# Two-layer network of gated FFNs, attention, gated linear attention and pooling

A Trainium2 kernel in Tile, and a series of changes to it. Each change is traced through the code, then its result is given.

The kernel runs two layers over 256 tokens held as two row tiles of 128; each layer is a gated FFN, a mixer (attention, gated linear attention, pooling) and a second gated FFN, each followed by a layer norm. The large weights stream from HBM on the sync queue and are split by ACT and DVE into high and low F32R parts, so `mm3` forms each of their products from three matmuls on PE. Python generators interleave the two row tiles: `ffn_steps` yields 33 times per row tile, and `ffn` advances the two by counts. PSUM holds eight one-bank tiles (two `acc`, one `g` and one `tr` per row tile), and SBUF tiles rotate through tagged slots. Semaphores generated from the tracked reads and writes of each tile order the engines.

## The inputs

The reference program's inputs, by name, type and shape:

~~~text
x: float32 [1, 256, 1024]
ln_g: float32 [2, 3, 1024]
ln_b: float32 [2, 3, 1024]
ffn_wg: float32 [2, 2, 1024, 2816]
ffn_wu: float32 [2, 2, 1024, 2816]
ffn_wd: float32 [2, 2, 2816, 1024]
w_in: float32 [2, 1024, 2344]
w_out: float32 [2, 1024, 1024]
cmp_pe: float32 [2, 2, 32, 64]
cmp_w1: float32 [2, 2, 2048, 64]
cmp_w2: float32 [2, 2, 64, 64]
pool_w: float32 [2, 4, 64, 64]
pool_scale: float32 [2, 256]
gla_wa2: float32 [2, 16, 128]
gla_ba: float32 [2, 128]
gla_norm_g: float32 [2, 256]
~~~

## The kernel

This version passes the check below.

~~~python
from contextlib import ExitStack
import numpy as np
import concourse.bass as bass
import concourse.tile as tile
from concourse import mybir
import concourse._compat as _compat
def _warn_once_fixed(msg, *args, **kwargs):
    pass
_compat.warn_once_per_call_stack = _warn_once_fixed
_compat.log.warn_once_per_call_stack = _warn_once_fixed
bass.log.warn_once_per_call_stack = _warn_once_fixed
F32 = mybir.dt.float32
F32R = mybir.dt.float32r
BF16 = mybir.dt.bfloat16
U8 = mybir.dt.uint8
AF = mybir.ActivationFunctionType
ALU = mybir.AluOpType
AX = mybir.AxisListType
L = 2
D = 1024
DFF = 2816
NCH = DFF // 256
ALPHA = (2.0 * L) ** 0.25
LN_EPS = 1e-5
RMS_EPS = 1e-6
BIG = 1e30
GELU_C = 0.7978845608028654
POOL_WINDOWS = (2, 4, 8, 16)
W3 = 296
LEAD = 3
AHEAD = 1
WARM = ((7, 512), (4, 128))
WIN_ORDER = (3, 0, 1, 2, 4)
ORDER = ("g0 k0 g1 q0 k1 c v0 a0 a0 a0 a0 q1 v1 a0 r1 a0 a1 a1 r0 a1 a1 a1 a1 a1 a1 a1 a1 s "
         "p0 l0 w0 w0 w0 p1 w0 w1 l1 w1 w0 w1 w1 w1")
TAGS = {
    "b2": (("c0", "c1", "qm"), 4),
    "b1": (("zr", "sq", "pl", "c2", "gr", "kv"), 3),
    "b05": (("c3", "az", "mn", "gaT", "qt", "kt", "kq"), 6),
    "P": (("P",), 3),
    "pT": (("pT",), 3),
}
def build(ctx, tc, d):
    nc = tc.nc
    PE, ACT, DVE, POOL = nc.tensor, nc.scalar, nc.vector, nc.gpsimd
    cst = ctx.enter_context(tc.tile_pool(name="cst", bufs=1))
    wp = ctx.enter_context(tc.tile_pool(name="wp", bufs=1))
    act = ctx.enter_context(tc.tile_pool(name="act", bufs=1))
    mix = ctx.enter_context(tc.tile_pool(name="mix", bufs=2))
    psum = ctx.enter_context(tc.tile_pool(name="psum", bufs=2, space=bass.MemoryType.PSUM))
    X = []
    ACT.preload_act_table_set("silu_and_others")
    ident = cst.tile([128, 128], F32, name="ident")
    nc.sync.dma_start(out=ident, in_=d["ident"])
    def load_x(t, h):
        if h == 0:
            X.append(act.tile([128, D], F32, name=f"x{t}"))
        s = slice(h * 512, (h + 1) * 512)
        nc.sync.dma_start(out=X[t][:, s], in_=d["x"][0, t * 128:(t + 1) * 128, s])
    def const(name, shape, dt=F32):
        c = cst.tile(shape, dt, name=name)
        nc.sync.dma_start(out=c, in_=d[name])
        return c
    identb = cst.tile([128, 128], BF16, name="identb")
    caub = cst.tile([128, 128], BF16, name="caub")
    mask0 = caub[:, None, :].to_broadcast([128, 4, 128])
    glam = cst.tile([128, 128], U8, name="glam")
    K = {}
    def late_constants():
        for nm, shape in (("cmask", [128, 2, 16]), ("mask8", [128, 8]), ("hmask", [128, 4]),
                          ("band", [128, 4, 128]), ("bandp", [128, 2, 4, 16])):
            K[nm] = const(nm, shape)
        for nm, dst in (("cau", caub), ("glam", glam)):
            tl = mix.tile([128, 128], F32, name=nm + "f", tag="b2", bufs=4)
            nc.sync.dma_start(out=tl, in_=d[nm])
            DVE.tensor_copy(out=dst, in_=tl)
        DVE.tensor_copy(out=identb, in_=ident)
    warmed = []
    last_pe = [None]
    def warm_up():
        for n, w in WARM[len(warmed):][:1]:
            warmed.append(bank("acc", 1) if not warmed else warmed[0])
            for i in range(n):
                last_pe[0] = PE.matmul(warmed[0][:, :w], zw[:, 0:128], zw[:, :w], start=True, stop=True)
    zw = mix.tile([128, 512], BF16, name="zw", tag="b2", bufs=4)
    DVE.memset(zw, 0.0)
    ones = cst.tile([128, 64], F32, name="ones")
    POOL.memset(ones, 1.0)
    mhalf = cst.tile([128, 4], F32, name="mhalf")
    POOL.memset(mhalf, -0.5)
    ksh = cst.tile([128, 2, 2, 256], F32R, name="ksh")
    ksl = cst.tile([128, 2, 2, 256], F32R, name="ksl")
    vbd = []
    ats = []
    for t in range(2):
        vbd.append(cst.tile([128, 2, 2, 64], F32, name=f"vbd{t}"))
        a = cst.tile([128, 4, 128], F32, name=f"at{t}")
        POOL.memset(a, 0.0)
        ats.append(a)
    zA = cst.tile([128, 8, 16, 4], F32, name="zA")
    zB = cst.tile([128, 8, 16, 4], F32, name="zB")
    grep = cst.tile([128, 4, 2, 16], F32, name="grep")
    POOL.memset(grep, 0.0)
    units = []
    def halves(src, w):
        units.append([(a, w) for a in src])
    for l in range(L):
        def ffn_units(f):
            def down(c):
                halves([d["wd"][l, f, (2 * c + h) * 128:(2 * c + h + 1) * 128, :] for h in range(2)], 1024)
            for c in range(NCH):
                for q in range(2):
                    halves([d["wgu"][l, f, c, 2 * q + h] for h in range(2)], 1024)
                if c:
                    down(c - 1)
            down(NCH - 1)
        ffn_units(0)
        for c in WIN_ORDER:
            for q in range(2):
                if c == 3:
                    halves([d["win3"][l, 2 * q + h] for h in range(2)], 2 * W3)
                else:
                    halves([d["win"][l, min(c, 3), 2 * q + h] for h in range(2)], 1024)
        for q in range(4):
            halves([d["wout"][l, (2 * q + h) * 128:(2 * q + h + 1) * 128, :] for h in range(2)], 1024)
        ffn_units(1)
    made = []
    last_dma = [None]
    x1_after = []
    def split_half(src, w, parts=1, between=None):
        raw = wp.tile([128, 1024], F32, name="raw", bufs=3)
        wh = wp.tile([128, 1024], F32R, name="wh", bufs=8)
        wl = wp.tile([128, 1024], F32R, name="wl", bufs=8)
        for i in range(parts):
            s = slice(i * w // parts, (i + 1) * w // parts)
            last_dma[0] = nc.sync.dma_start(out=raw[:, s], in_=src[:, s])
            if between:
                between[i]()
            ACT.activation(out=wh[:, s], in_=raw[:, s], func=AF.Copy)
            DVE.tensor_sub(out=wl[:, s], in0=raw[:, s], in1=wh[:, s].bitcast(F32))
        return wh, wl
    def split_weights(n):
        while len(made) < min(n, len(units)):
            made.append([split_half(src, w) for src, w in units[len(made)]])
    pos = [0, 0]
    def unit(t):
        u = pos[t]
        pos[t] += 1
        split_weights(u + 1 + AHEAD)
        return made[u]
    def mm3(ps, xh, xl, wh, wl, start, stop):
        PE.matmul(ps, xh, wh, start=start, stop=False)
        PE.matmul(ps, xh, wl, start=False, stop=False)
        last_pe[0] = PE.matmul(ps, xl, wh, start=False, stop=stop)
    def split(hi, lo, src):
        ACT.activation(out=hi, in_=src, func=AF.Copy)
        DVE.tensor_sub(out=lo, in0=src, in1=hi.bitcast(F32))
    class Bank:
        def __init__(self):
            self.first = None
        def mm(self, out, lhsT, rhs):
            if self.first is None:
                self.first = PE.matmul(out, lhsT, rhs, start=True, stop=False, skip_group_check=True)
            else:
                with tc.issue_after(self.first.ins):
                    PE.matmul(out, lhsT, rhs, start=False, stop=True, skip_group_check=True)
    def bank(kind, t):
        return psum.tile([128, 512], F32, name=f"{kind}{t}", bufs=2 if kind == "acc" else 1)
    def transposes(t, srcs, kind="tr"):
        p = bank(kind, t)
        for i, s in enumerate(srcs):
            last_pe[0] = PE.transpose(p[:, i * 128:(i + 1) * 128], s, ident)
        return p
    XT = [None, None]
    def make_xT(t, qs=(0, 1)):
        if 0 in qs:
            XT[t] = (act.tile([128, 8, 128], F32R, name=f"xh{t}"), act.tile([128, 8, 128], F32R, name=f"xl{t}"))
        xh, xl = XT[t]
        for q in qs:
            p = transposes(t, [X[t][:, (4 * q + i) * 128:(4 * q + i + 1) * 128] for i in range(4)], ("tr", "acc")[q])
            split(xh[:, 4 * q:4 * q + 4, :], xl[:, 4 * q:4 * q + 4, :], p.rearrange("p (a b) -> p a b", a=4))
    lnp = {}
    def ln_params(l, i):
        if (l, i) not in lnp:
            r = []
            for nm in ("ln_g", "ln_b"):
                tl = act.tile([128, D], F32, name="lnp_" + nm)
                src = d[nm][l, i]
                src = bass.AP(tensor=src.tensor, offset=src.offset, ap=[[0, 128], [1, D]])
                (nc.gpsimd if l + i else nc.sync).dma_start(out=tl, in_=src)
                r.append(tl)
            lnp[l, i] = r
        return lnp[l, i]
    def layer_norm(t, accs, l, i):
        g, b = ln_params(l, i)
        x = X[t]
        st = mix.tile([128, 2, 6], F32, name=f"st{t}", bufs=1)
        for h in range(2):
            s = slice(h * 512, (h + 1) * 512)
            DVE.scalar_tensor_tensor(out=x[:, s], in0=x[:, s], scalar=ALPHA, in1=accs[h], op0=ALU.mult, op1=ALU.add)
            DVE.bn_stats(out=st[:, h, :], in_=x[:, s])
        mv = mix.tile([128, 2], F32, name=f"mv{t}", bufs=1)
        DVE.bn_aggr(out=mv, in_=st)
        ve = mix.tile([128, 2], F32, name=f"ve{t}", bufs=1)
        DVE.tensor_scalar(out=ve[:, 0:1], in0=mv[:, 1:2], scalar1=LN_EPS, scalar2=None, op0=ALU.add)
        POOL.tensor_tensor(out=ve[:, 1:2], in0=ve[:, 0:1], in1=mhalf[:, 0:1], op=ALU.pow)
        for h in range(2):
            s = slice(h * 512, (h + 1) * 512)
            DVE.scalar_tensor_tensor(out=x[:, s], in0=x[:, s], scalar=mv[:, 0:1], in1=g[:, s], op0=ALU.subtract,
                                     op1=ALU.mult)
            DVE.scalar_tensor_tensor(out=x[:, s], in0=x[:, s], scalar=ve[:, 1:2], in1=b[:, s], op0=ALU.mult,
                                     op1=ALU.add)
            if (l, i) == (L - 1, 2):
                nc.sync.dma_start(out=d["out"][0, t * 128:(t + 1) * 128, s], in_=x[:, s])
    def ffn_steps(t, l, i):
        xh, xl = XT[t]
        hts, accs = {}, []
        def glu(c):
            ps = bank("g" if c else "acc", t)
            for q in range(2):
                u = unit(t)
                for h in range(2):
                    wh, wl = u[h]
                    for kk in range(2):
                        k = 4 * q + 2 * h + kk
                        s = slice(kk * 512, kk * 512 + 512)
                        mm3(ps, xh[:, k, :], xl[:, k, :], wh[:, s], wl[:, s], k == 0, k == 7)
                        x1_after.append(last_pe[0])
                if q == 0:
                    yield
            sg = act.tile([128, 256], F32, name="sg", bufs=2)
            ACT.activation(out=sg, in_=ps[:, 0:256], func=AF.Silu)
            hh = act.tile([128, 256], F32, name="hh", bufs=2)
            DVE.scalar_tensor_tensor(out=hh, in0=sg, scalar=0.5, in1=ps[:, 256:512], op0=ALU.mult, op1=ALU.mult)
            hts[c] = hh
        def h_T(c):
            hh = hts[c]
            p = transposes(t, [hh[:, 0:128], hh[:, 128:256]])
            hi = act.tile([128, 2, 128], F32R, name="hi", bufs=3)
            lo = act.tile([128, 2, 128], F32R, name="lo", bufs=3)
            split(hi, lo, p[:, 0:256].rearrange("p (a b) -> p a b", a=2))
            hts[c] = (hi, lo)
        def down(c):
            if c == 0:
                accs.extend([bank("acc", t), bank("acc", t)])
            u = unit(t)
            hi, lo = hts.pop(c)
            order = [(kk, h) for kk in range(2) for h in range(2)]
            if c == NCH - 1:
                order.sort(key=lambda o: o[1])
            for kk, h in order:
                wh, wl = u[kk]
                s = slice(h * 512, h * 512 + 512)
                mm3(accs[h], hi[:, kk, :], lo[:, kk, :], wh[:, s], wl[:, s],
                    c == 0 and kk == 0, c == NCH - 1 and kk == 1)
        for c in range(NCH):
            yield from glu(c)
            yield
            if c == NCH - 1:
                h_T(c)
            if c:
                down(c - 1)
            if c < NCH - 1:
                h_T(c)
            if c:
                yield
        down(NCH - 1)
        layer_norm(t, accs, l, i)
        if (l, i) != (L - 1, 2):
            make_xT(t)
        yield
    def layer_small(l):
        s = {}
        q = nc.gpsimd if l else nc.sync
        def ld(nm, shape, src):
            tl = cst.tile(shape, F32, name="s_" + nm)
            q.dma_start(out=tl, in_=src)
            s[nm] = tl
        ld("wa2", [128, 128], d["wa2"][l])
        ld("cols", [128, 3], d["cols"][l])
        ng = d["gla_norm_g"][l]
        ld("ng", [128, 256], bass.AP(tensor=ng.tensor, offset=ng.offset, ap=[[0, 128], [1, 256]]))
        ld("pe", [128, 2, 8, 4], d["pe"][l])
        ld("w1", [128, 16, 128], d["w1"][l])
        ld("w2k", [128, 128], d["w2k"][l])
        ld("w2v", [128, 64], d["w2v"][l])
        ld("pw", [128, 2, 128], d["pw"][l])
        return s
    class Mix:
        def __init__(self, l):
            self.l = l
            self.sm = layer_small(l)
            self.t = [dict(), dict()]
    def mt(t, name, shape, dt=F32):
        for tag, (names, n) in TAGS.items():
            if name in names:
                return mix.tile(shape, dt, name=f"{name}{t}", tag=tag, bufs=n)
        return mix.tile(shape, dt, name=f"{name}{t}", bufs=1)
    def win_mm(m, t, n, kind):
        xh, xl = XT[t]
        ps = bank(kind, t)
        for q in range(2):
            u = unit(t)
            for h in range(2):
                wh, wl = u[h]
                for kk in range(2):
                    k = 4 * q + 2 * h + kk
                    s = slice(kk * n, kk * n + n)
                    mm3(ps[:, :n], xh[:, k, :], xl[:, k, :], wh[:, s], wl[:, s], k == 0, k == 7)
        return ps
    def chunk_gates(m, t):
        v, sm = m.t[t], m.sm
        ps = win_mm(m, t, W3, "g")
        grs = v["grs"] = mt(t, "grs", [128, 256])
        c3 = mt(t, "c3", [128, 128])
        ACT.activation(out=c3, in_=ps[:, 168:296], func=AF.Copy)
        if t == 0:
            silu = ACT.activation(out=grs, in_=ps[:, 0:256], func=AF.Silu)
            with tc.issue_after(silu.ins):
                m.table = ACT.preload_act_table_set("natural_log_exp_and_others")
        else:
            gr = mt(t, "gr", [128, 256])
            ACT.activation(out=gr, in_=ps[:, 0:256], func=AF.Copy)
        eg = v["eg"] = mt(t, "eg", [128, 3, 4, 2])
        egf = eg.rearrange("p a b c -> p (a b c)")
        with tc.issue_after(m.table.ins):
            ACT.activation(out=egf, in_=c3[:, 104:128], func=AF.Exp, scale=-1.0)
        DVE.tensor_scalar(out=egf, in0=egf, scalar1=1.0, scalar2=None, op0=ALU.add)
        if t == 1:
            ACT.activation(out=grs, in_=gr, func=AF.Exp, scale=-1.0)
            DVE.tensor_scalar(out=grs, in0=grs, scalar1=1.0, scalar2=None, op0=ALU.add)
            DVE.reciprocal(out=grs, in_=grs)
            POOL.tensor_mul(out=grs, in0=grs, in1=gr)
        POOL.tensor_mul(out=grs, in0=grs, in1=sm["ng"])
        p = transposes(t, [c3])
        gaT = mt(t, "gaT", [128, 128])
        DVE.tensor_copy(out=gaT, in_=p[:, 0:128])
        zp = bank("tr", t)
        PE.matmul(zp[:, 0:128], sm["wa2"], gaT, start=True, stop=True)
        az = mt(t, "az", [128, 128])
        mn = mt(t, "mn", [128, 128])
        ba = sm["cols"][:, 0:1]
        ACT.activation(out=az, in_=zp[:, 0:128], func=AF.Abs, bias=ba)
        DVE.tensor_scalar(out=mn, in0=zp[:, 0:128], scalar1=ba, scalar2=0.0, op0=ALU.add, op1=ALU.min)
        ACT.activation(out=az, in_=az, func=AF.Exp, scale=-1.0)
        ACT.activation(out=az, in_=az, func=AF.Ln, bias=1.0)
        DVE.tensor_sub(out=mn, in0=mn, in1=az)
        bc = mt(t, "bc", [128, 128])
        for c in range(2):
            s = slice(c * 64, c * 64 + 64)
            DVE.tensor_tensor_scan(out=bc[:, s], data0=ones, data1=mn[:, s], initial=0.0, op0=ALU.mult, op1=ALU.add)
        bl = mt(t, "bl", [128, 2])
        DVE.tensor_scalar(out=bl, in0=bc[:, 63:128:64], scalar1=1.0 / 16, scalar2=None, op0=ALU.mult)
        eb = v["eb"] = mt(t, "eb", [128, 128])
        enb = v["enb"] = mt(t, "enb", [128, 128])
        ekh = v["ekh"] = mt(t, "ekh", [128, 128])
        ACT.activation(out=eb, in_=bc, func=AF.Exp, scale=1.0 / 16)
        ACT.activation(out=enb, in_=bc, func=AF.Exp, scale=-1.0 / 16)
        for c in range(2):
            s = slice(c * 64, c * 64 + 64)
            ACT.activation(out=ekh[:, s], in_=bc[:, s], func=AF.Exp, scale=-1.0 / 16, bias=bl[:, c:c + 1])
    def chunk_keys(m, t):
        sm = m.sm
        ps = win_mm(m, t, 512, "acc")
        c0 = mt(t, "c0", [128, 4, 2, 64])
        ACT.activation(out=c0, in_=ps[:, 0:256].rearrange("p (a d) -> p a d", a=4)[:, :, None, :].to_broadcast([128, 4, 2, 64]),
                       func=AF.Copy)
        kv = mt(t, "kv", [128, 256])
        ACT.activation(out=kv, in_=ps[:, 256:512], func=AF.Copy)
        p = transposes(t, [c0[:, i].rearrange("p a d -> p (a d)") for i in range(4)])
        pk = p.rearrange("p (b g c) -> p g b c", b=2, g=2)
        ts = slice(t * 128, (t + 1) * 128)
        split(ksh[:, :, :, ts], ksl[:, :, :, ts], pk)
        p2 = transposes(t, [kv[:, 0:128], kv[:, 128:256]])[:, 0:256].rearrange("p (a b) -> p a b", a=2)
        zr = mt(t, "zr", [128, 8, 8, 4])
        zr5 = zr.rearrange("p a i (k g) -> p a i k g", k=2)
        for g in range(2):
            for par in range(2):
                src = p2[g * 64:(g + 1) * 64].rearrange("p k (i a r) -> p k i a r", a=8, r=2)[:, :, :, :, par]
                dst = zr5[par * 64:(par + 1) * 64, :, :, :, g].rearrange("p a i k -> p k i a")
                DVE.tensor_copy(out=dst, in_=src)
        for ab, z in ((0, zA), (1, zB)):
            DVE.tensor_tensor(out=z[:, :, t * 8:t * 8 + 8, :], in0=zr,
                              in1=sm["pe"][:, ab, :, None, :].to_broadcast([128, 8, 8, 4]), op=ALU.add)
    def compress(m):
        sm = m.sm
        hp = bank("tr", 1)
        for ab, z in ((0, zA), (1, zB)):
            for pp in range(8):
                PE.matmul(hp[:, 0:60], sm["w1"][:, ab * 8 + pp, :], z[:, pp, ab:ab + 15, :].rearrange("p a b -> p (a b)"),
                          start=(ab == 0 and pp == 0), stop=(ab == 1 and pp == 7))
        xg = mt("", "xg", [128, 2, 15])
        for kv in range(2):
            DVE.tensor_copy(out=xg[kv * 64:(kv + 1) * 64],
                            in_=hp[kv * 64:(kv + 1) * 64, 0:60].rearrange("p (i k g) -> p k g i", k=2, g=2)[:, kv])
        gs = mt("", "tg", [128, 2, 15])
        DVE.tensor_mul(out=gs, in0=xg, in1=xg)
        DVE.tensor_scalar(out=gs, in0=gs, scalar1=0.044715, scalar2=1.0, op0=ALU.mult, op1=ALU.add)
        DVE.tensor_mul(out=gs, in0=gs, in1=xg)
        ACT.activation(out=gs, in_=gs, func=AF.Exp, scale=-2.0 * GELU_C)
        DVE.tensor_scalar(out=gs, in0=gs, scalar1=1.0, scalar2=None, op0=ALU.add)
        DVE.reciprocal(out=gs, in_=gs)
        DVE.tensor_mul(out=gs, in0=gs, in1=xg)
        DVE.tensor_copy(out=grep[:, :, :, 0:15], in_=gs[:, None, :, :].to_broadcast([128, 4, 2, 15]))
        kp = bank("tr", 1)
        gflat = grep.rearrange("p a b c -> p (a b c)")
        PE.matmul(kp[:, 0:128], sm["w2k"], gflat, start=True, stop=True)
        kcb = m.kcb = mt("", "kcb", [128, 2, 2, 16], F32R)
        split(kcb[:, :, 0], kcb[:, :, 1], kp[:, 0:32].rearrange("p (a b) -> p a b", a=2))
        vp = bank("tr", 1)
        PE.matmul(vp[:, 0:64], gflat, sm["w2v"], start=True, stop=True)
        vblk = m.vblk = mt("", "vblk", [128, 8, 64])
        DVE.tensor_tensor(out=vblk, in0=vp[:, None, 0:64].to_broadcast([128, 8, 64]),
                          in1=K["mask8"][:, :, None].to_broadcast([128, 8, 64]), op=ALU.mult)
    def chunk_values(m, t):
        v, l = m.t[t], m.l
        eb, enb, ekh = v["eb"], v["enb"], v["ekh"]
        ps = win_mm(m, t, 512, "acc")
        ACT.activation(out=vbd[t], in_=ps[:, 0:256].rearrange("p (b g c) -> p b g c", b=2, g=2), func=AF.Copy)
        c2 = mt(t, "c2", [128, 256])
        DVE.tensor_copy(out=c2, in_=ps[:, 256:512])
        p = transposes(t, [c2[:, 0:128], c2[:, 128:256]])
        gqT, gkT = p[:, 0:128], p[:, 128:256]
        qt = mt(t, "qt", [128, 128])
        kt = mt(t, "kt", [128, 128])
        DVE.tensor_mul(out=qt, in0=gqT, in1=eb)
        DVE.tensor_mul(out=kt, in0=gkT, in1=enb)
        kq = mt(t, "kq", [128, 128])
        DVE.tensor_mul(out=kq[:, 0:64], in0=gkT[:, 0:64], in1=ekh[:, 0:64])
        DVE.tensor_copy(out=kq[:, 64:128], in_=kt[:, 64:128])
        qm = mt(t, "qm", [128, 2, 4, 64])
        DVE.tensor_tensor(out=qm, in0=qt.rearrange("p (c q) -> p c q", c=2)[:, :, None, :].to_broadcast([128, 2, 4, 64]),
                          in1=K["hmask"][:, None, :, None].to_broadcast([128, 2, 4, 64]), op=ALU.mult)
        qm2 = qm.rearrange("p c h q -> p c (h q)")
        a1 = bank("tr", t)
        bk = Bank()
        bk.mm(a1[:, 0:256], kt, qm2[:, 0, :])
        bk.mm(a1[:, 256:512], kq, qm2[:, 1, :])
        at = ats[t]
        for c in range(2):
            s = slice(c * 64, c * 64 + 64)
            DVE.copy_predicated(out=at[:, :, s], mask=glam[:, None, s].to_broadcast([128, 4, 64]),
                                data=a1[:, c * 256:(c + 1) * 256].rearrange("p (a b) -> p a b", a=4))
        if t == 0:
            kh0 = m.kh0 = mt(t, "kh0", [128, 128])
            DVE.tensor_scalar(out=kh0[:, 0:64], in0=kq[:, 0:64], scalar1=eb[:, 127:128], scalar2=None, op0=ALU.mult)
            DVE.tensor_mul(out=kh0[:, 64:128], in0=gkT[:, 64:128], in1=ekh[:, 64:128])
        else:
            kh0 = m.kh0
            kh1 = mt(t, "kh1", [128, 128])
            DVE.tensor_scalar(out=kh1, in0=kh0, scalar1=eb[:, 63:64], scalar2=None, op0=ALU.mult)
            a3 = bank("tr", t)
            PE.matmul(a3[:, 0:256], kh0, qm2[:, 0, :], start=True, stop=True)
            PE.matmul(a3[:, 256:512], kh1, qm2[:, 1, :], start=True, stop=True)
            at01 = v["at01"] = mt(t, "at01", [128, 4, 128])
            for c in range(2):
                ACT.activation(out=at01[:, :, c * 64:(c + 1) * 64],
                               in_=a3[:, c * 256:(c + 1) * 256].rearrange("p (a b) -> p a b", a=4), func=AF.Copy)
    def chunk_queries(m, t):
        v = m.t[t]
        ps = win_mm(m, t, 512, "g")
        qs = v["qs"] = mt(t, "qs", [128, 8, 128], F32R)
        ps8 = ps.rearrange("p (a d) -> p a d", a=8)
        for q in range(2):
            c1 = mt(t, "c1", [128, 4, 2, 64])
            ACT.activation(out=c1, in_=ps8[:, 4 * q:4 * q + 4, None, :].to_broadcast([128, 4, 2, 64]), func=AF.Copy)
            p = transposes(t, [c1[:, i].rearrange("p a d -> p (a d)") for i in range(4)])
            p4 = p.rearrange("p (a b) -> p a b", a=4)
            o = qs[:, 4 * q:4 * q + 4, :]
            ACT.activation(out=o, in_=p4, func=AF.Copy, scale=-0.125)
            DVE.scalar_tensor_tensor(out=o[64:128], in0=p4[64:128], scalar=-0.125, in1=o[64:128].bitcast(F32), op0=ALU.mult,
                                     op1=ALU.subtract)
    def chunk_rest(m, t):
        v = m.t[t]
        ps = win_mm(m, t, 512, "g")
        c4 = v["c4"] = mt(t, "c4", [128, 512])
        ACT.activation(out=c4, in_=ps, func=AF.Copy)
    def cat_tiles(m, t):
        v = m.t[t]
        if "cat" not in v:
            v["cat"] = (act.tile([128, 8, 128], F32R, name=f"ch{t}", tag=f"xh{t}"),
                        act.tile([128, 8, 128], F32R, name=f"cl{t}", tag=f"xl{t}"))
        return v["cat"]
    def attention(m, t):
        v = m.t[t]
        qs, eg = v["qs"], v["eg"]
        cf = mt(t, "cf", [128, 4, 2, 2])
        sums = mt(t, "sums", [128, 4, 2, 2])
        mx = mt(t, "mx", [128, 4, 2, 2])
        if t == 0:
            items = [(j, (0, 1)) for j in range(4)]
            nk = 128
        else:
            items = [(j, (g,)) for j in range(4) for g in range(2)]
            nk = 256
        ng = 512 // nk
        P = {}
        def softmax(i):
            j, gs = items[i]
            gsl = slice(gs[0], gs[-1] + 1)
            sc = bank(("acc", "g")[i % 2], t)
            sc3 = sc.rearrange("p (a b) -> p a b", a=ng)
            bk = Bank()
            for n, g in enumerate(gs):
                for kk in (ksh, ksl):
                    bk.mm(sc3[:, 2 * n:2 * n + 2, :], qs[:, 2 * j + g, :], kk[:, g, :, 0:nk])
            bk.mm(sc3[:, :, nk - 128:nk], identb, mask0[:, 0:ng, :])
            pj = P[i] = mt(t, "P", [128, ng, nk])
            mxv = mx[:, j, gsl, :].rearrange("p a b -> p (a b)")
            cfv = cf[:, j, gsl, :].rearrange("p a b -> p (a b)")
            DVE.tensor_reduce(out=mxv, in_=sc3, axis=AX.X, op=ALU.min)
            for k in range(ng):
                g, br = gs[k // 2], k % 2
                m.last_exp = ACT.activation(out=pj[:, k, :], in_=sc3[:, k, :], func=AF.Exp, scale=-1.0,
                                            bias=mx[:, j, g, br:br + 1], accum_out=sums[:, j, g, br:br + 1])
            DVE.tensor_mul(out=cf[:, j, gsl], in0=sums[:, j, gsl], in1=eg[:, 1:3, j, gsl].rearrange("p b g -> p g b"))
            DVE.reciprocal(out=cfv, in_=cfv)
            DVE.tensor_tensor(out=pj, in0=pj, in1=cfv[:, :, None].to_broadcast([128, ng, nk]), op=ALU.mult)
        C = {}
        def cmp_softmax():
            kcb = m.kcb
            sc = bank("tr", t)
            bk = Bank()
            for h in range(8):
                bk.mm(sc[:, h * 32:(h + 1) * 32], qs[:, h, :], kcb[:, h % 2].rearrange("p a b -> p (a b)"))
            sc4 = sc[:, 0:256].rearrange("p (a k b) -> p a k b", a=8, k=2)
            pc = C["pc"] = mt(t, "pc", [128, 8, 16])
            m8 = mt(t, "m8", [128, 8])
            DVE.tensor_tensor(out=pc, in0=sc4[:, :, 0, :], in1=K["cmask"][:, t, None, :].to_broadcast([128, 8, 16]),
                              op=ALU.add)
            DVE.tensor_tensor(out=pc, in0=pc, in1=sc4[:, :, 1, :], op=ALU.add)
            DVE.tensor_reduce(out=m8, in_=pc, axis=AX.X, op=ALU.min)
            DVE.tensor_scalar(out=m8, in0=m8, scalar1=BIG / 10, scalar2=None, op0=ALU.min)
            DVE.tensor_tensor(out=pc, in0=pc, in1=m8[:, :, None].to_broadcast([128, 8, 16]), op=ALU.subtract)
            ACT.activation(out=pc, in_=pc, func=AF.Exp, scale=-1.0)
            DVE.tensor_reduce(out=m8, in_=pc, axis=AX.X, op=ALU.add)
            DVE.tensor_scalar(out=m8, in0=m8, scalar1=0.5, scalar2=None, op0=ALU.max)
            DVE.tensor_mul(out=m8, in0=m8, in1=eg[:, 0].rearrange("p a b -> p (a b)"))
            DVE.reciprocal(out=m8, in_=m8)
            DVE.tensor_tensor(out=pc, in0=pc, in1=m8[:, :, None].to_broadcast([128, 8, 16]), op=ALU.mult)
        def cmp_transpose():
            p = transposes(t, [C["pc"].rearrange("p a b -> p (a b)")])
            pcT = C["pcT"] = mt(t, "pcT", [128, 128])
            DVE.tensor_copy(out=pcT, in_=p[:, 0:128])
        bks = [Bank(), Bank()]
        op = []
        PT = {}
        def transpose_p(i):
            pj = P.pop(i).rearrange("p a b -> p (a b)")
            p = transposes(t, [pj[:, k * 128:(k + 1) * 128] for k in range(4)])
            pT = PT[i] = mt(t, "pT", [128, 4, 128])
            ACT.activation(out=pT, in_=p.rearrange("p (a b) -> p a b", a=4), func=AF.Copy)
        def values(i):
            if t == 1 and i % 2 == 0:
                return
            j = items[i][0]
            if not op:
                op.append(bank("acc", t))
            pts = (PT[i], PT.pop(i)) if t == 0 else (PT.pop(i - 1), PT.pop(i))
            for br in range(2):
                for k in range(t + 1):
                    for g in range(2):
                        n = (g * 2 + br) if t == 0 else (br * 2 + k)
                        bks[g].mm(op[0][g * 64:(g + 1) * 64, j * 128:(j + 1) * 128], vbd[k][:, br, g, :], pts[g][:, n, :])
        n = len(items)
        softmax(0)
        softmax(1)
        cmp_softmax()
        yield
        transpose_p(0)
        for i in range(n):
            if i + 2 < n:
                softmax(i + 2)
            if i + 1 < n:
                transpose_p(i + 1)
            if i == 1:
                cmp_transpose()
            values(i)
            yield
        for j in range(4):
            with tc.issue_after(bks[0].first.ins):
                bks[1].mm(op[0][:, j * 128:(j + 1) * 128], m.vblk[:, 2 * j:2 * j + 2, :].rearrange("p a b -> p (a b)"),
                          C["pcT"])
        cth, ctl = cat_tiles(m, t)
        split(cth[:, 0:4, :], ctl[:, 0:4, :], op[0].rearrange("p (a b) -> p a b", a=4))
        yield
    def gla_out(m, t):
        v = m.t[t]
        at, c4 = ats[t], v["c4"]
        cth, ctl = cat_tiles(m, t)
        ob = bank("tr", t)
        if t == 0:
            for h in range(4):
                PE.matmul(ob[:, h * 64:(h + 1) * 64], at[:, h, :], c4[:, h * 64:(h + 1) * 64], start=True, stop=True)
        else:
            c40 = m.t[0]["c4"]
            bk = Bank()
            for h in range(4):
                s = slice(h * 64, (h + 1) * 64)
                bk.mm(ob[:, s], v["at01"][:, h, :], c40[:, s])
                bk.mm(ob[:, s], at[:, h, :], c4[:, s])
        ob4 = ob[:, 0:256].rearrange("p (a b) -> p a b", a=4)
        sq = mt(t, "sq", [128, 4, 64])
        ACT.activation(out=sq, in_=ob4, func=AF.Square)
        ms = mt(t, "ms", [128, 8])
        DVE.tensor_reduce(out=ms[:, 0:4], in_=sq, axis=AX.X, op=ALU.add)
        DVE.tensor_scalar(out=ms[:, 0:4], in0=ms[:, 0:4], scalar1=1.0 / 64, scalar2=RMS_EPS, op0=ALU.mult, op1=ALU.add)
        POOL.tensor_tensor(out=ms[:, 4:8], in0=ms[:, 0:4], in1=mhalf, op=ALU.pow)
        DVE.tensor_tensor(out=sq, in0=ob4, in1=ms[:, 4:8, None].to_broadcast([128, 4, 64]), op=ALU.mult)
        sqf = sq.rearrange("p a b -> p (a b)")
        DVE.tensor_mul(out=sqf, in0=sqf, in1=v["grs"])
        p = transposes(t, [sqf[:, 0:128], sqf[:, 128:256]])
        split(cth[:, 6:8, :], ctl[:, 6:8, :], p[:, 0:256].rearrange("p (a b) -> p a b", a=2))
    def pooling(m, t):
        v, sm = m.t[t], m.sm
        c4 = v["c4"]
        cth, ctl = cat_tiles(m, t)
        pb = bank("tr", t)
        bks = [Bank(), Bank()]
        for pr in range(2):
            for s in range(2):
                g = 2 * pr + s
                us = slice(256 + g * 64, 256 + (g + 1) * 64)
                o = pb[s * 64:(s + 1) * 64, pr * 128:(pr + 1) * 128]
                bks[s].mm(o, c4[:, us], K["band"][:, g, :])
            for s in range(2):
                g = 2 * pr + s
                us = slice(256 + g * 64, 256 + (g + 1) * 64)
                o = pb[s * 64:(s + 1) * 64, pr * 128:pr * 128 + 16]
                bks[s].mm(o, m.t[0]["c4"][:, us], K["bandp"][:, t, g, :])
        pl = mt(t, "pl", [128, 2, 128])
        DVE.tensor_copy(out=pl, in_=pb[:, 0:256].rearrange("p (a b) -> p a b", a=2))
        yp = bank("tr", t)
        for pr in range(2):
            PE.matmul(yp[:, pr * 128:(pr + 1) * 128], sm["pw"][:, pr, :], pl[:, pr, :], start=True, stop=True)
        for pr in range(2):
            sc_ = sm["cols"][:, 1 + pr:2 + pr]
            s = yp[:, pr * 128:(pr + 1) * 128]
            ACT.activation(out=cth[:, 4 + pr, :], in_=s, func=AF.Copy, scale=sc_)
            DVE.scalar_tensor_tensor(out=ctl[:, 4 + pr, :], in0=s, scalar=sc_, in1=cth[:, 4 + pr, :].bitcast(F32),
                                     op0=ALU.mult, op1=ALU.subtract)
    def wout(m, t):
        cth, ctl = cat_tiles(m, t)
        accs = [bank("acc", t), bank("acc", t)]
        for q in range(4):
            u = unit(t)
            order = [(kk, h) for kk in range(2) for h in range(2)]
            if q == 3:
                order.sort(key=lambda o: o[1])
            for kk, h in order:
                k = 2 * q + kk
                wh, wl = u[kk]
                s = slice(h * 512, h * 512 + 512)
                mm3(accs[h], cth[:, k, :], ctl[:, k, :], wh[:, s], wl[:, s], k == 0, k == 7)
            yield
        layer_norm(t, accs, m.l, 1)
        make_xT(t)
    def run(g, n=None):
        k = 0
        while n is None or k < n:
            if next(g, "end") == "end":
                return
            k += 1
    def ffn(l, i):
        gens = [ffn_steps(t, l, i) for t in range(2)]
        n = 3 * NCH
        done = [0, 0]
        def go(t, k):
            run(gens[t], k)
            done[t] += k
        if (l, i) == (0, 0):
            warm_up()
            load_x(0, 0)
            make_xT(0, (0,))
            with tc.issue_after(last_pe[0].ins):
                warm_up()
            first = split_half(*units[0][0], 2, (lambda: load_x(0, 1), lambda: load_x(1, 0)))
            with tc.issue_after(last_pe[0].ins):
                make_xT(0, (1,))
            load_x(1, 1)
            made.append([first, split_half(*units[0][1])])
            gens[0] = ffn_steps(0, l, i)
            go(0, 1)
            with tc.issue_after(x1_after[0].ins):
                make_xT(1)
            gens[1] = ffn_steps(1, l, i)
            go(1, 1)
            go(0, 1)
            go(1, 1)
            go(0, 1)
        else:
            go(0, LEAD)
        while done[0] < n - LEAD + 1:
            go(1, min(2, done[0] - done[1] - 1) if done[0] - done[1] > 2 else 1)
            if done[0] - done[1] <= 1:
                go(0, 1)
            if not m0 and done[0] >= 12:
                with tc.issue_after(last_dma[0].ins):
                    late_constants()
                    m0.append(Mix(0))
                    ln_params(0, 0)
        go(0, n - done[0])
        return gens[1], n - done[1]
    m0 = []
    rest = None
    for l in range(L):
        rest = ffn(l, 0)
        run(*rest)
        m = m0[0] if l == 0 else Mix(l)
        att = [attention(m, t) for t in range(2)]
        out = [wout(m, t) for t in range(2)]
        for op in ORDER.split():
            t = int(op[1]) if len(op) > 1 else 0
            if op == "c":
                compress(m)
            elif op == "s":
                with tc.issue_after(m.last_exp.ins):
                    ACT.preload_act_table_set("silu_and_others")
            elif op[0] == "a":
                run(att[t], 1)
            elif op[0] == "w":
                run(out[t], 1)
            else:
                {"g": chunk_gates, "k": chunk_keys, "q": chunk_queries, "v": chunk_values, "r": chunk_rest, "p": pooling,
                 "l": gla_out}[op[0]](m, t)
        for g in att + out:
            assert next(g, "end") == "end"
        rest = ffn(l, 2)
        run(*rest)
def _layout(inp):
    f = {k: np.asarray(v) for k, v in inp.items()}
    a = {}
    c = np.ascontiguousarray
    for k in ("x", "ln_g", "ln_b", "gla_norm_g"):
        a[k] = c(f[k])
    a["wd"] = c(f["ffn_wd"])
    wg = f["ffn_wg"].reshape(L, 2, 4, 2, 128, NCH, 256)
    wu = f["ffn_wu"].reshape(L, 2, 4, 2, 128, NCH, 256)
    gu = np.stack([wg, wu], axis=6)
    a["wgu"] = c(gu.transpose(0, 1, 5, 2, 4, 3, 6, 7).reshape(L, 2, NCH, 4, 128, 1024))
    q = [h * 64 + np.arange(64) for j in range(4) for h in (j, 4 + j)]
    r = np.arange
    gl = np.array([1280 + (g * 4 + j) * 3 + br for br in range(3) for j in range(4) for g in range(2)])
    chunks = [
        np.concatenate([r(768, 896), r(1024, 1152), r(512, 640), r(640, 768)]),
        np.concatenate(q),
        np.concatenate([r(896, 1024), r(1152, 1280), r(1560, 1688), r(1688, 1816)]),
        np.concatenate([r(1816, 2072), r(1304, 1560)]),
    ]
    wi = f["w_in"].reshape(L, 4, 2, 128, 2344)
    a["win"] = c(np.stack([wi[..., ch] for ch in chunks], axis=1).transpose(0, 1, 2, 4, 3, 5).reshape(L, 4, 4, 128, 1024))
    c3 = np.concatenate([r(2088, 2344), r(2072, 2088), gl])
    a["win3"] = c(wi[..., c3].transpose(0, 1, 3, 2, 4).reshape(L, 4, 128, 2 * W3))
    rows = np.concatenate(q + [r(512, 768), r(768, 1024)])
    a["wout"] = c(f["w_out"][:, rows, :])
    pe = f["cmp_pe"].reshape(L, 2, 2, 8, 2, 64)
    pe = pe.transpose(0, 4, 5, 2, 3, 1).reshape(L, 128, 2, 8, 2)
    a["pe"] = c(np.repeat(pe, 2, axis=4))
    w1 = f["cmp_w1"].reshape(L, 2, 16, 128, 64)
    a["w1"] = c(w1.transpose(0, 3, 2, 1, 4).reshape(L, 128, 16, 128))
    w2 = f["cmp_w2"]
    dt = w2.dtype
    a["w2k"] = np.zeros((L, 128, 128), dt)
    a["w2k"][:, :64, :64] = w2[:, 0]
    a["w2k"][:, :64, 64:] = w2[:, 0]
    a["w2v"] = np.zeros((L, 128, 64), dt)
    a["w2v"][:, 64:] = w2[:, 1]
    a["pw"] = np.zeros((L, 128, 2, 128), dt)
    for g in range(4):
        s = (g % 2) * 64
        a["pw"][:, s:s + 64, g // 2, s:s + 64] = f["pool_w"][:, g]
    a["wa2"] = np.zeros((L, 128, 128), dt)
    a["wa2"][:, 88:104] = f["gla_wa2"]
    a["cols"] = c(np.concatenate([f["gla_ba"][:, :, None], f["pool_scale"].reshape(L, 2, 128).transpose(0, 2, 1)], axis=2))
    f4 = np.float32
    i, j = np.arange(128)[:, None], np.arange(128)[None, :]
    a["ident"] = np.eye(128, dtype=f4)
    a["cau"] = np.where(j <= i, 0, BIG).astype(f4)
    n = np.arange(16)[None, None, :]
    tt = np.arange(2)[None, :, None] * 128 + i[:, :, None]
    a["cmask"] = np.where((n < 15) & (n * 16 + 31 <= tt), 0, BIG).astype(f4)
    a["mask8"] = (np.arange(8)[None, :] == i // 16).astype(f4)
    a["hmask"] = np.where(np.arange(4)[None, :] == i // 32, 32.0 ** -0.5, 0).astype(f4)
    a["glam"] = (i <= j).astype(f4)
    band = np.zeros((128, 4, 128), f4)
    bandp = np.zeros((128, 2, 4, 16), f4)
    for g, w in enumerate(POOL_WINDOWS):
        win = (i <= j) & (i > j - w)
        band[:, g] = np.where(win, f4(1) / f4(w), 0) - (i == j)
        bandp[:, 0, g] = np.where(win & (j < w), f4(1) / (j + 1).astype(f4) - f4(1) / f4(w), 0)[:, :16]
        bandp[:, 1, g] = np.where(i - 128 > j - w, f4(1) / f4(w), 0)[:, :16]
    a["band"], a["bandp"] = band, bandp
    return {k: c(v) for k, v in a.items()}
def kernel(**inputs):
    import concourse.bacc as bacc
    from concourse.bass_utils import run_bass_kernel_spmd
    nc = bacc.Bacc("TRN2", target_bir_lowering=False, num_devices=1)
    arrays, d = {}, {}
    for name, a in _layout(inputs).items():
        arrays["in_" + name] = a
        d[name] = nc.dram_tensor("in_" + name, a.shape, mybir.dt.from_np(a.dtype), kind="ExternalInput").ap()
    d["out"] = nc.dram_tensor("out_0_dram", (1, 256, D), F32, kind="ExternalOutput").ap()
    with tile.TileContext(nc) as tc:
        with ExitStack() as ctx:
            build(ctx, tc, d)
    r = run_bass_kernel_spmd(nc, [arrays], core_ids=[0])
    return r.results[0]["out_0_dram"]
~~~

## The check

Each version is built for the chip and then run in the instruction-level simulator with its race detector on. The run must end, and the outputs must be finite and agree with the reference within bounds. A version can fail by a data race (a PSUM bank conflict among them), a semaphore race, a deadlock, NaN or inf, wrong values, a read of memory that it has not written, or a refusal by the build. The simulator fills memory that was never written with NaN and refuses most reads of bytes that still belong to an earlier tile. Tile gives a tile its slot at its first write; tiles of one tag take their slots in the order in which the code first writes them, while other ready work may be reordered; a deadlock over slots is found when the kernel is built.

## Change 1, to the kernel above

~~~diff
--- before.py
+++ after.py
@@ -1,4 +1,4 @@
-from contextlib import ExitStack
+from contextlib import ExitStack, nullcontext
 import numpy as np
 import concourse.bass as bass
 import concourse.tile as tile
@@ -172,6 +172,7 @@
             last_pe[0] = PE.transpose(p[:, i * 128:(i + 1) * 128], s, ident)
         return p
     XT = [None, None]
+    last_silu = [None]
     def make_xT(t, qs=(0, 1)):
         if 0 in qs:
             XT[t] = (act.tile([128, 8, 128], F32R, name=f"xh{t}"), act.tile([128, 8, 128], F32R, name=f"xl{t}"))
@@ -186,8 +187,7 @@
             for nm in ("ln_g", "ln_b"):
                 tl = act.tile([128, D], F32, name="lnp_" + nm)
                 src = d[nm][l, i]
-                src = bass.AP(tensor=src.tensor, offset=src.offset, ap=[[0, 128], [1, D]])
-                (nc.gpsimd if l + i else nc.sync).dma_start(out=tl, in_=src)
+                (nc.gpsimd if l + i else nc.sync).dma_start(out=tl, in_=bass.AP(tensor=src.tensor, offset=src.offset, ap=[[0, 128], [1, D]]))
                 r.append(tl)
             lnp[l, i] = r
         return lnp[l, i]
@@ -203,11 +203,14 @@
         DVE.bn_aggr(out=mv, in_=st)
         ve = mix.tile([128, 2], F32, name=f"ve{t}", bufs=1)
         DVE.tensor_scalar(out=ve[:, 0:1], in0=mv[:, 1:2], scalar1=LN_EPS, scalar2=None, op0=ALU.add)
-        POOL.tensor_tensor(out=ve[:, 1:2], in0=ve[:, 0:1], in1=mhalf[:, 0:1], op=ALU.pow)
-        for h in range(2):
-            s = slice(h * 512, (h + 1) * 512)
-            DVE.scalar_tensor_tensor(out=x[:, s], in0=x[:, s], scalar=mv[:, 0:1], in1=g[:, s], op0=ALU.subtract,
-                                     op1=ALU.mult)
+        rstd = POOL.tensor_tensor(out=ve[:, 1:2], in0=ve[:, 0:1], in1=mhalf[:, 0:1], op=ALU.pow)
+        last = (l, i) == (L - 1, 2) and t == 1
+        n = 4 if last else 2
+        for h in range(n):
+            s = slice(h * D // n, (h + 1) * D // n)
+            with tc.issue_after(rstd.ins) if last and h >= 2 else nullcontext():
+                (POOL if last and h >= 2 else DVE).scalar_tensor_tensor(
+                    out=x[:, s], in0=x[:, s], scalar=mv[:, 0:1], in1=g[:, s], op0=ALU.subtract, op1=ALU.mult)
             DVE.scalar_tensor_tensor(out=x[:, s], in0=x[:, s], scalar=ve[:, 1:2], in1=b[:, s], op0=ALU.mult,
                                      op1=ALU.add)
             if (l, i) == (L - 1, 2):
@@ -229,7 +232,7 @@
                 if q == 0:
                     yield
             sg = act.tile([128, 256], F32, name="sg", bufs=2)
-            ACT.activation(out=sg, in_=ps[:, 0:256], func=AF.Silu)
+            last_silu[0] = ACT.activation(out=sg, in_=ps[:, 0:256], func=AF.Silu)
             hh = act.tile([128, 256], F32, name="hh", bufs=2)
             DVE.scalar_tensor_tensor(out=hh, in0=sg, scalar=0.5, in1=ps[:, 256:512], op0=ALU.mult, op1=ALU.mult)
             hts[c] = hh
@@ -256,13 +259,9 @@
         for c in range(NCH):
             yield from glu(c)
             yield
-            if c == NCH - 1:
-                h_T(c)
+            h_T(c)
             if c:
                 down(c - 1)
-            if c < NCH - 1:
-                h_T(c)
-            if c:
                 yield
         down(NCH - 1)
         layer_norm(t, accs, l, i)
@@ -707,6 +706,8 @@
         rest = ffn(l, 0)
         run(*rest)
         m = m0[0] if l == 0 else Mix(l)
+        for t in range(2):
+            m.t[t]["xT"] = XT[t]
         att = [attention(m, t) for t in range(2)]
         out = [wout(m, t) for t in range(2)]
         for op in ORDER.split():
~~~

The change calls h_T(c) ahead of down(c - 1) in every chunk, splits the last layer norm into quarters with two subtract-multiply steps on POOL, and records last_silu and xT. Two things are to be checked: whether the three buffers each of hi and lo cover every tile live across both row tiles, and whether POOL accepts scalar_tensor_tensor on x, g and mv, ordered with DVE.

`hi` and `lo` have `bufs=3` each, and both row tiles draw on them. In one segment `h_T(c)` makes pair c and `down(c - 1)` then pops pair c - 1, so at each yield a row tile holds at most one pair. When `h_T(c)` first writes, the live pairs are at most its own c - 1, one of the other row tile and the new one: 3 of 3 slots. Every older pair was read by a `down` earlier in the code, so a slot wait points backward and the buffers suffice.

In the last layer norm of row tile 1, `n` is 4. Steps h = 0 and h = 1 run on DVE. At h = 2, columns 512 to 768, `(POOL if last and h >= 2 else DVE).scalar_tensor_tensor(` picks POOL with the per-partition pointer `scalar=mv[:, 0:1]`. The Trainium skill, under VectorE: DVE Perf Modes, counts this operation among the Vector engine's instructions, and no other engine has it. `tc.issue_after(rstd.ins)` settles order only. The tracked write of `x[:, s]` would order DVE's scaling, but the program is refused at this call.

Verdict: the build refuses it.

Result: the version was refused by the build.

~~~text
ValueError: I-8768: Engine Pool is invalid for TensorScalarPtr instruction. Must be DVE. A scalar_tensor_tensor runs only on the Vector engine (DVE), and the compiler refuses the program. Use nc.vector.scalar_tensor_tensor
  line 730, in build: run(*rest)
  line 660, in run: if next(g, "end") == "end":
  line 267, in ffn_steps: layer_norm(t, accs, l, i)
  line 212, in layer_norm: (POOL if last and h >= 2 else DVE).scalar_tensor_tensor(
~~~

## Change 2, to the kernel above

~~~diff
--- before.py
+++ after.py
@@ -1,4 +1,4 @@
-from contextlib import ExitStack
+from contextlib import ExitStack, nullcontext
 import numpy as np
 import concourse.bass as bass
 import concourse.tile as tile
@@ -172,6 +172,7 @@
             last_pe[0] = PE.transpose(p[:, i * 128:(i + 1) * 128], s, ident)
         return p
     XT = [None, None]
+    last_silu = [None]
     def make_xT(t, qs=(0, 1)):
         if 0 in qs:
             XT[t] = (act.tile([128, 8, 128], F32R, name=f"xh{t}"), act.tile([128, 8, 128], F32R, name=f"xl{t}"))
@@ -186,8 +187,7 @@
             for nm in ("ln_g", "ln_b"):
                 tl = act.tile([128, D], F32, name="lnp_" + nm)
                 src = d[nm][l, i]
-                src = bass.AP(tensor=src.tensor, offset=src.offset, ap=[[0, 128], [1, D]])
-                (nc.gpsimd if l + i else nc.sync).dma_start(out=tl, in_=src)
+                (nc.gpsimd if l + i else nc.sync).dma_start(out=tl, in_=bass.AP(tensor=src.tensor, offset=src.offset, ap=[[0, 128], [1, D]]))
                 r.append(tl)
             lnp[l, i] = r
         return lnp[l, i]
@@ -203,11 +203,14 @@
         DVE.bn_aggr(out=mv, in_=st)
         ve = mix.tile([128, 2], F32, name=f"ve{t}", bufs=1)
         DVE.tensor_scalar(out=ve[:, 0:1], in0=mv[:, 1:2], scalar1=LN_EPS, scalar2=None, op0=ALU.add)
-        POOL.tensor_tensor(out=ve[:, 1:2], in0=ve[:, 0:1], in1=mhalf[:, 0:1], op=ALU.pow)
-        for h in range(2):
-            s = slice(h * 512, (h + 1) * 512)
-            DVE.scalar_tensor_tensor(out=x[:, s], in0=x[:, s], scalar=mv[:, 0:1], in1=g[:, s], op0=ALU.subtract,
-                                     op1=ALU.mult)
+        rstd = POOL.tensor_tensor(out=ve[:, 1:2], in0=ve[:, 0:1], in1=mhalf[:, 0:1], op=ALU.pow)
+        last = (l, i) == (L - 1, 2) and t == 1
+        n = 4 if last else 2
+        for h in range(n):
+            s = slice(h * D // n, (h + 1) * D // n)
+            with tc.issue_after(rstd.ins) if last and h >= 2 else nullcontext():
+                (POOL if last and h >= 2 else DVE).scalar_tensor_tensor(
+                    out=x[:, s], in0=x[:, s], scalar=mv[:, 0:1], in1=g[:, s], op0=ALU.subtract, op1=ALU.mult)
             DVE.scalar_tensor_tensor(out=x[:, s], in0=x[:, s], scalar=ve[:, 1:2], in1=b[:, s], op0=ALU.mult,
                                      op1=ALU.add)
             if (l, i) == (L - 1, 2):
@@ -229,7 +232,7 @@
                 if q == 0:
                     yield
             sg = act.tile([128, 256], F32, name="sg", bufs=2)
-            ACT.activation(out=sg, in_=ps[:, 0:256], func=AF.Silu)
+            last_silu[0] = ACT.activation(out=sg, in_=ps[:, 0:256], func=AF.Silu)
             hh = act.tile([128, 256], F32, name="hh", bufs=2)
             DVE.scalar_tensor_tensor(out=hh, in0=sg, scalar=0.5, in1=ps[:, 256:512], op0=ALU.mult, op1=ALU.mult)
             hts[c] = hh
@@ -707,6 +710,8 @@
         rest = ffn(l, 0)
         run(*rest)
         m = m0[0] if l == 0 else Mix(l)
+        for t in range(2):
+            m.t[t]["xT"] = XT[t]
         att = [attention(m, t) for t in range(2)]
         out = [wout(m, t) for t in range(2)]
         for op in ORDER.split():
~~~

The change splits the final layer norm of the second row tile into quarters, moves the subtract-multiply of the last two to POOL behind rstd, and records last_silu and xT. Two things are to be checked: whether POOL can execute scalar_tensor_tensor with mv as its scalar, and whether each DVE scaling of x reads its quarter only after POOL has written it.

`mv` is a `[128, 2]` tile, so `scalar=mv[:, 0:1]` is one value per partition, read through a pointer beside the tensors `x[:, s]` and `g[:, s]`. For `(l, i) == (L - 1, 2)` and `t == 1` the loop has four steps, and h = 0 and h = 1 go to DVE. At h = 2 the expression `(POOL if last and h >= 2 else DVE)` yields POOL. The kernel's other compute calls on POOL are `memset`, `tensor_mul` and `tensor_tensor`, none with a pointer scalar. The Trainium skill's page VectorE: DVE Perf Modes lists scalar_tensor_tensor with its pointer scalar as a Vector instruction, and it belongs to that engine alone. The call for columns 512 to 768 names an engine that cannot carry it.

The second place concerns order only. DVE's scaling reads the `x[:, s]` that the preceding step writes; that read after write is tracked and becomes a semaphore wait across engines. It also reads `ve[:, 1:2]`, written by `rstd`. The order is right, yet the build stops at h = 2, before h = 3 is issued.

Verdict: the build refuses it.

Result: the version was refused by the build.

~~~text
ValueError: I-8768: Engine Pool is invalid for TensorScalarPtr instruction. Must be DVE. A scalar_tensor_tensor runs only on the Vector engine (DVE), and the compiler refuses the program. Use nc.vector.scalar_tensor_tensor
  line 734, in build: run(*rest)
  line 664, in run: if next(g, "end") == "end":
  line 271, in ffn_steps: layer_norm(t, accs, l, i)
  line 212, in layer_norm: (POOL if last and h >= 2 else DVE).scalar_tensor_tensor(
~~~

## Change 3, to the kernel above

~~~diff
--- before.py
+++ after.py
@@ -1,4 +1,4 @@
-from contextlib import ExitStack
+from contextlib import ExitStack, nullcontext
 import numpy as np
 import concourse.bass as bass
 import concourse.tile as tile
@@ -172,6 +172,7 @@
             last_pe[0] = PE.transpose(p[:, i * 128:(i + 1) * 128], s, ident)
         return p
     XT = [None, None]
+    last_silu = [None]
     def make_xT(t, qs=(0, 1)):
         if 0 in qs:
             XT[t] = (act.tile([128, 8, 128], F32R, name=f"xh{t}"), act.tile([128, 8, 128], F32R, name=f"xl{t}"))
@@ -186,8 +187,7 @@
             for nm in ("ln_g", "ln_b"):
                 tl = act.tile([128, D], F32, name="lnp_" + nm)
                 src = d[nm][l, i]
-                src = bass.AP(tensor=src.tensor, offset=src.offset, ap=[[0, 128], [1, D]])
-                (nc.gpsimd if l + i else nc.sync).dma_start(out=tl, in_=src)
+                (nc.gpsimd if l + i else nc.sync).dma_start(out=tl, in_=bass.AP(tensor=src.tensor, offset=src.offset, ap=[[0, 128], [1, D]]))
                 r.append(tl)
             lnp[l, i] = r
         return lnp[l, i]
@@ -203,9 +203,11 @@
         DVE.bn_aggr(out=mv, in_=st)
         ve = mix.tile([128, 2], F32, name=f"ve{t}", bufs=1)
         DVE.tensor_scalar(out=ve[:, 0:1], in0=mv[:, 1:2], scalar1=LN_EPS, scalar2=None, op0=ALU.add)
-        POOL.tensor_tensor(out=ve[:, 1:2], in0=ve[:, 0:1], in1=mhalf[:, 0:1], op=ALU.pow)
-        for h in range(2):
-            s = slice(h * 512, (h + 1) * 512)
+        rstd = POOL.tensor_tensor(out=ve[:, 1:2], in0=ve[:, 0:1], in1=mhalf[:, 0:1], op=ALU.pow)
+        last = (l, i) == (L - 1, 2) and t == 1
+        n = 4 if last else 2
+        for h in range(n):
+            s = slice(h * D // n, (h + 1) * D // n)
             DVE.scalar_tensor_tensor(out=x[:, s], in0=x[:, s], scalar=mv[:, 0:1], in1=g[:, s], op0=ALU.subtract,
                                      op1=ALU.mult)
             DVE.scalar_tensor_tensor(out=x[:, s], in0=x[:, s], scalar=ve[:, 1:2], in1=b[:, s], op0=ALU.mult,
@@ -229,7 +231,7 @@
                 if q == 0:
                     yield
             sg = act.tile([128, 256], F32, name="sg", bufs=2)
-            ACT.activation(out=sg, in_=ps[:, 0:256], func=AF.Silu)
+            last_silu[0] = ACT.activation(out=sg, in_=ps[:, 0:256], func=AF.Silu)
             hh = act.tile([128, 256], F32, name="hh", bufs=2)
             DVE.scalar_tensor_tensor(out=hh, in0=sg, scalar=0.5, in1=ps[:, 256:512], op0=ALU.mult, op1=ALU.mult)
             hts[c] = hh
@@ -256,12 +258,9 @@
         for c in range(NCH):
             yield from glu(c)
             yield
-            if c == NCH - 1:
-                h_T(c)
             if c:
                 down(c - 1)
-            if c < NCH - 1:
-                h_T(c)
+            h_T(c)
             if c:
                 yield
         down(NCH - 1)
@@ -707,6 +706,8 @@
         rest = ffn(l, 0)
         run(*rest)
         m = m0[0] if l == 0 else Mix(l)
+        for t in range(2):
+            m.t[t]["xT"] = XT[t]
         att = [attention(m, t) for t in range(2)]
         out = [wout(m, t) for t in range(2)]
         for op in ORDER.split():
~~~

The change runs the final layer norm of the second row tile in quarters on DVE, always calls h_T(c) after down(c - 1), and records last_silu and xT. Two things are to be checked: whether down(NCH - 1) finds its hi and lo complete with h_T issued just before it, and whether the quarter slices normalise and store each column of x exactly once.

At c = 10, `down(9)` is issued, then `h_T(10)`, then a yield, then `down(NCH - 1)`. `h_T(10)` transposes `hh` into a `tr` bank; ACT writes `hi`, DVE writes `lo`, and `mm3` on PE reads both, so each read follows a tracked write and waits on its semaphore. `down(9)` has already popped pair 9, so the new pair and one of the other row tile take 2 of 3 slots. The sums in `accs` stay open meanwhile, but a `[128, 512]` F32 tile fills one 2048-byte bank, so the transposes touch a different bank. The pair is complete when read.

For the final norm of row tile 1, `h * D // n` with n = 4 gives starts 0, 256, 512 and 768, each slice ending at the next start or at 1024. Every column is subtracted and scaled once on DVE and stored by one of four disjoint DMAs after its write. `mv` comes from `bn_aggr` over both 512-column halves, so no quarter is overwritten before its statistics are read. `m.t[t]["xT"] = XT[t]` stores a Python tuple and issues nothing.

Verdict: it passes the check.

Result: the version passed the check.

## Change 4, to the kernel above

~~~diff
--- before.py
+++ after.py
@@ -172,6 +172,7 @@
             last_pe[0] = PE.transpose(p[:, i * 128:(i + 1) * 128], s, ident)
         return p
     XT = [None, None]
+    last_silu = [None]
     def make_xT(t, qs=(0, 1)):
         if 0 in qs:
             XT[t] = (act.tile([128, 8, 128], F32R, name=f"xh{t}"), act.tile([128, 8, 128], F32R, name=f"xl{t}"))
@@ -256,13 +257,9 @@
         for c in range(NCH):
             yield from glu(c)
             yield
-            if c == NCH - 1:
-                h_T(c)
+            h_T(c)
             if c:
                 down(c - 1)
-            if c < NCH - 1:
-                h_T(c)
-            if c:
                 yield
         down(NCH - 1)
         layer_norm(t, accs, l, i)
~~~

The change calls h_T(c) ahead of down(c - 1) in every chunk of ffn_steps instead of the last chunk only, and adds an unused last_silu list. Two things are to be checked: whether three buffers each of hi and lo suffice for all tiles live at once across both row tiles, and whether ffn_steps still yields as often as ffn counts with n = 3 * NCH.

`h_T(c)` now runs before `down(c - 1)`, so for a moment one row tile owns two pairs of `hi` and `lo`. After `down(c - 1)` pops pair c - 1 it owns one again, and the yield comes only then. The other row tile, paused at a yield, owns at most one. At the first write of a new pair the count is therefore at most 1 + 1 + 1 = 3, equal to `bufs=3`, and every older pair had its last read in a `down` that stands earlier in the code. The slot wait always points backward. The transposes use the `tr` bank, the sums the `acc` banks, and `h_T` calls no `unit`, so the weight order stays the same.

`glu` yields once, at `q == 0`, and the loop yields once after it. For c = 0 that makes 2. For c = 1 to 10 the `yield` under `if c:` adds a third, making 30. The one after `layer_norm` brings the total to 33, and `n = 3 * NCH` is 33 with `NCH` = 11. Both generators reach their layer norm within the counted steps.

Verdict: it passes the check.

Result: the version passed the check.

## Change 5, on top of change 3

~~~diff
--- before.py
+++ after.py
@@ -208,8 +208,9 @@
         n = 4 if last else 2
         for h in range(n):
             s = slice(h * D // n, (h + 1) * D // n)
-            DVE.scalar_tensor_tensor(out=x[:, s], in0=x[:, s], scalar=mv[:, 0:1], in1=g[:, s], op0=ALU.subtract,
-                                     op1=ALU.mult)
+            with tc.issue_after(rstd.ins) if last and h >= 2 else nullcontext():
+                (POOL if last and h >= 2 else DVE).scalar_tensor_tensor(
+                    out=x[:, s], in0=x[:, s], scalar=mv[:, 0:1], in1=g[:, s], op0=ALU.subtract, op1=ALU.mult)
             DVE.scalar_tensor_tensor(out=x[:, s], in0=x[:, s], scalar=ve[:, 1:2], in1=b[:, s], op0=ALU.mult,
                                      op1=ALU.add)
             if (l, i) == (L - 1, 2):
~~~

The change moves the subtract-multiply of the last two quarters in the final layer norm of the second row tile from DVE to POOL, issued after rstd. Two things are to be checked: whether POOL supports scalar_tensor_tensor with a per-partition scalar from mv, and whether the POOL writes to x are ordered after DVE's earlier writes and before DVE's scaling by ve.

In the version it starts from, `rstd` names the POOL `pow` that writes `ve[:, 1:2]`, and all four quarters call scalar_tensor_tensor on DVE. Here the engine depends on h: for `t == 1` in the last norm `last` is true, so h = 0 and h = 1 stay on DVE and h = 2 and h = 3 name POOL. The operation takes `x[:, s]`, `g[:, s]` and the `[128, 1]` pointer `mv[:, 0:1]`. Under VectorE: DVE Perf Modes the Trainium skill lists it with its pointer scalar among the Vector engine's instructions, and it exists on that engine only. The POOL call for slice 512 to 768 has no instruction to become.

As to order, POOL's step overwrites `x` columns that DVE last wrote in the first loop, reads `mv` from `bn_aggr`, and precedes DVE's scaling by `ve`. Each is a tracked dependency on one tile and becomes a semaphore wait, while `tc.issue_after(rstd.ins)` queues the step behind `rstd`. The order holds. The program is refused at h = 2, when the call on POOL is built.

Verdict: the build refuses it.

Result: the version was refused by the build.

~~~text
ValueError: I-8768: Engine Pool is invalid for TensorScalarPtr instruction. Must be DVE. A scalar_tensor_tensor runs only on the Vector engine (DVE), and the compiler refuses the program. Use nc.vector.scalar_tensor_tensor
  line 731, in build: run(*rest)
  line 661, in run: if next(g, "end") == "end":
  line 268, in ffn_steps: layer_norm(t, accs, l, i)
  line 212, in layer_norm: (POOL if last and h >= 2 else DVE).scalar_tensor_tensor(
~~~
